# A change to a kernel

A Trainium2 kernel in raw Bass for eight cores. Each change is traced through the code before it is run; then its result is given, and at the end why.

## The inputs

From the reference program:

~~~python
D_MODEL = 1024
BATCH = 8
SEQ = 4096
DEPTH = 2
N_EVEN = (DEPTH + 1) // 2
N_ODD = DEPTH // 2
RMS_EPS = 1e-5
LN_EPS = 1e-5
D_FF = 4 * D_MODEL
GM_WIDTH = D_MODEL
GM_GROUPS = 8
GM_CH = GM_WIDTH // GM_GROUPS
GM_CHUNK = 128
SSM_D_INNER = D_MODEL
SSM_HEADDIM = 64
SSM_HEADS = SSM_D_INNER // SSM_HEADDIM
SSM_GROUPS = 4
SSM_STATE = 128
SSM_CONV = 4
SSD_CHUNK = 128
SSM_CONV_DIM = SSM_D_INNER + 2 * SSM_GROUPS * SSM_STATE
IN_EVEN = 2 * GM_WIDTH + SSM_D_INNER + SSM_CONV_DIM + SSM_HEADS
MIX_EVEN = GM_WIDTH + SSM_D_INNER
ATTN_HEADS = 16
ATTN_KV_HEADS = 2
ATTN_HEAD_DIM = 64
ATTN_WINDOW = 128
ATTN_BLOCK = ATTN_WINDOW
QKV_DIM = (ATTN_HEADS + 2 * ATTN_KV_HEADS) * ATTN_HEAD_DIM
kernel_name = "hybrid_gmlp_ssd_swa_sinks"
def setup_inputs(seed: int = 0) -> dict:
    key = jax.random.key(seed)
    ks = jax.random.split(key, 24)
    nrm = jax.random.normal
    f32 = jnp.float32
    dt0 = jnp.exp(jax.random.uniform(ks[10], (N_EVEN, SSM_HEADS), f32, np.log(1e-3), np.log(1e-1)))
    return {
        "x": nrm(ks[0], (BATCH, SEQ, D_MODEL), f32),
        "norm_mix_g": 1.0 + 0.02 * nrm(ks[1], (DEPTH, D_MODEL), f32),
        "norm_mlp_g": 1.0 + 0.02 * nrm(ks[2], (DEPTH, D_MODEL), f32),
        "final_norm_g": 1.0 + 0.02 * nrm(ks[3], (D_MODEL,), f32),
        "w_in_even": nrm(ks[4], (N_EVEN, D_MODEL, IN_EVEN), f32) * D_MODEL ** -0.5,
        "w_out_even": nrm(ks[5], (N_EVEN, MIX_EVEN, D_MODEL), f32) * MIX_EVEN ** -0.5,
        "gm_ln_g": 1.0 + 0.02 * nrm(ks[6], (N_EVEN, GM_WIDTH), f32),
        "gm_ln_b": 0.02 * nrm(ks[7], (N_EVEN, GM_WIDTH), f32),
        "gm_w_s": nrm(ks[8], (N_EVEN, GM_GROUPS, GM_CHUNK, GM_CHUNK), f32) * 0.5 * GM_CHUNK ** -0.5,
        "gm_b_s": 1.0 + 0.02 * nrm(ks[9], (N_EVEN, GM_GROUPS, GM_CHUNK), f32),
        "ssm_conv_w": nrm(ks[11], (N_EVEN, SSM_CONV, SSM_CONV_DIM), f32) * SSM_CONV ** -0.5,
        "ssm_conv_b": 0.02 * nrm(ks[12], (N_EVEN, SSM_CONV_DIM), f32),
        "ssm_dt_bias": dt0 + jnp.log(-jnp.expm1(-dt0)),
        "ssm_a_log": jnp.log(jax.random.uniform(ks[13], (N_EVEN, SSM_HEADS), f32, 1.0, 16.0)),
        "ssm_d": 1.0 + 0.1 * nrm(ks[14], (N_EVEN, SSM_HEADS), f32),
        "ssm_norm_g": 1.0 + 0.02 * nrm(ks[15], (N_EVEN, SSM_D_INNER), f32),
        "w_qkv": nrm(ks[16], (N_ODD, D_MODEL, QKV_DIM), f32) * D_MODEL ** -0.5,
        "b_qkv": 0.02 * nrm(ks[17], (N_ODD, QKV_DIM), f32),
        "w_o": nrm(ks[18], (N_ODD, ATTN_HEADS * ATTN_HEAD_DIM, D_MODEL), f32) * (ATTN_HEADS * ATTN_HEAD_DIM) ** -0.5,
        "b_o": 0.02 * nrm(ks[19], (N_ODD, D_MODEL), f32),
        "attn_sinks": 0.5 * nrm(ks[20], (N_ODD, ATTN_HEADS), f32),
        "w_up": nrm(ks[21], (DEPTH, D_MODEL, D_FF), f32) * D_MODEL ** -0.5,
        "w_down": nrm(ks[22], (DEPTH, D_FF, D_MODEL), f32) * D_FF ** -0.5,
    }
~~~

## The kernel

This version passes the check below. Parts that the changes do not touch are left out, as marked.

~~~python
import numpy as np
from contextlib import ExitStack
import concourse.bass as bass
import concourse.mybir as mybir
from concourse.bass_utils import run_bass_kernel_spmd
F32 = mybir.dt.float32
BF16 = mybir.dt.bfloat16
AF = mybir.ActivationFunctionType
ALU = mybir.AluOpType
AX = mybir.AxisListType
PP_GMIX0, PP_GMLP0, PP_GMIX1, PP_GMLP1 = 0, 8, 16, 24
PP_CONVW, PP_CONVB, PP_BQ, PP_BK, PP_NG, PP_LNG, PP_LNB = 32, 96, 112, 120, 121, 129, 137
# ... lines 13 to 24 left out
    def at(self, t, k=0):
        return self.sem, (t * self.per + k + 1) * self.unit
    def inc(self, t, k=0):
        assert self.given == t * self.per + k, (self.given, t, k)
        self.given += 1
        return self.sem, self.unit
# ... lines 31 to 50 left out
    for oc in range(16):
# ... lines 52 to 106 left out
        self.NT, self.nb, self.nw, self.twice = NT, nb, nw, twice
# ... lines 108 to 128 left out
def norm_order(NT):
    seq = [("a", 0, c) for c in range(4)]
    for t in range(NT):
        seq += [("b", t, c) for c in range(4)] + [("c", t, c) for c in range(4)]
        if t + 1 < NT:
# ... lines 134 to 143 stand in the diff
        return nc.dram_tensor(name, shape, dt, kind=kind).ap()
    def sb(name, shape, dt):
        return st.enter_context(nc.sbuf_tensor(name, shape, dt))
    def sig(name, per, unit=1):
        return Sig(nc, st, name, per, unit)
# ... lines 149 to 185 left out
    yTm = sb("yTm", [128, 8, 512], BF16)
    yTd = sb("yTd", [128, 8, 512], BF16)
# ... lines 188 to 190 left out
    ys = [sb("ys%d" % i, [128, 1024], BF16) for i in range(2)]
# ... lines 192 to 197 left out
    ident_bf = sb("ident_bf", [128, 128], BF16)
# ... lines 199 to 224 left out
    K = 1024
# ... lines 226 to 242 left out
    xcT = sview(8 * K, [16, 512], BF16)
    wT = [sview(8 * K + i * 4 * K, [16, 128], BF16) for i in range(2)]
    xtok = sview(24 * K, [4, 1024], BF16)
    mixB = sview(24 * K, [4, 8, 128], BF16)
    Btok = sview(32 * K, [4, 512], BF16)
    sz = sview(36 * K, [4, 1024], BF16)
# ... lines 249 to 256 left out
    aoT = sview(8 * K, [4, 8, 128], BF16)
    Pb = [sview(16 * K + i * K, [2, 256], BF16) for i in range(2)]
    PT = [sview(18 * K + i * K, [4, 128], BF16) for i in range(2)]
    attn = [sview(20 * K + i * 2 * K, [1024], BF16) for i in range(2)]
# ... lines 261 to 270 left out
    def bank16(b):
        return pairs[b // 2][:].bitcast(BF16)[:, (b % 2) * 1024:(b % 2 + 1) * 1024]
# ... lines 273 to 302 left out
    g_eps = sig("g_eps", 1)
# ... lines 304 to 317 stand in the diff
    p_sg = sig("p_sg", 16)
# ... lines 319 to 339 stand in the diff
    a_bo = sig("a_bo", 4)
# ... lines 341 to 347 stand in the diff
    v_co = sig("v_co", 5)
# ... lines 349 to 352 left out
    v_dt = sig("v_dt", 8)
# ... lines 354 to 356 left out
    v_wt = sig("v_wt", 16)
# ... lines 358 to 364 stand in the diff
    v_nm = sig("v_nm", 32)
    v_pt = sig("v_pt", 32)
# ... lines 367 to 369 left out
    v_at = sig("v_at", 4)
# ... lines 371 to 388 left out
    def ready_d(t, b):
        if t == 0 and b in SCALE_D:
            return d_scaled.at(SCALE_D.index(b))
        k = slots_d.slot(t, b)
        return d_cast[k].at(slots_d.cast(t, b)) if slots_d.is_cast(t, b) else d_fill[k].at(slots_d.fill(t, b))
    def kept_m(t, b):
# ... lines 395 to 400 stand in the diff
        if b < M_WOUT:
# ... lines 402 to 404 left out
        if b < M_KV:
            return p_mu[0].at(t, mlp_last_unit(b - M_MLP, 0))
        if b == M_KV:
            return p_q.at(t, 1)
# ... lines 409 to 421 left out
    def sync_program(sp):
        sp.dma_start(out=pp[:], in_=pp_d[:, :]).then_inc(*c_in[0].inc(0))
        sp.dma_start(out=bc[:, :, BC_BV:], in_=bc_d[:, BC_BV:].partition_broadcast(128)).then_inc(*c_in[1].inc(0))
        for c in range(4):
            sp.dma_start(out=h[0][:, c, :], in_=x_d[c * 128:(c + 1) * 128, :]).then_inc(*x0_in[c].inc(0))
        sp.dma_start(out=wdt_f, in_=w_in_d[:, 5120:5136].rearrange("(kc p) c -> p kc c", p=128)).then_inc(*c_in[4].inc(0))
        sp.dma_start(out=gmw_ld, in_=gmw_d.rearrange("g t s -> t g s")).then_inc(*c_in[2].inc(0))
        sp.dma_start(out=bs_f.unsqueeze(1), in_=gmb_d.partition_broadcast(128)).then_inc(*c_in[3].inc(0))
        sp.dma_start(out=bc[:, :, 0:BC_BV], in_=bc_d[:, 0:BC_BV].partition_broadcast(128)).then_inc(*c_in[5].inc(0))
# ... lines 431 to 434 left out
        def load_h(t):
# ... lines 436 to 438 left out
            sp.dma_start(out=h[t % 2][:], in_=x_d[t * 512:(t + 1) * 512, :].rearrange("(c p) d -> p c d", p=128)).then_inc(*h_in.inc(t - 1))
        def store_out(t):
            for c in range(4):
                sp.wait_ge(*v_fo.at(t, c))
                sp.dma_start(out=out_d[t * 512 + c * 128:t * 512 + (c + 1) * 128, :], in_=h[t % 2][:, c, :]).then_inc(*o_out[c].inc(t))
        def keep_m(t, b):
            if slots_m.is_kept(t, b):
                sp.wait_ge(*ready_m(t, b))
                k, n = slots_m.slot(t, b), 8 * cols_m[b]
                sp.dma_start(out=wscr_m[b, :, 0:n], in_=ring_m[k][:, 0:n]).then_inc(*m_kept[k].inc(slots_m.keep(t, b)))
        def keep_d(t, b):
            if slots_d.is_kept(t, b):
                sp.wait_ge(*ready_d(t, b))
                k = slots_d.slot(t, b)
                sp.dma_start(out=wscr_d[b], in_=ring_d[k][:]).then_inc(*d_kept[k].inc(slots_d.keep(t, b)))
        def refill_m(t, b):
            nxt = slots_m.after(t, b)
            if nxt and not slots_m.is_cast(*nxt):
                b2 = nxt[1]
                sp.wait_ge(*kept_m(1 if b2 in TWICE_M else 0, b2))
                if slots_m.is_kept(t, b):
                    sp.wait_ge(*kept_m(t, b))
                sp.wait_ge(*used_m(t, b))
                k, n = slots_m.slot(*nxt), 8 * cols_m[b2]
                sp.dma_start(out=ring_m[k][:, 0:n], in_=wscr_m[b2, :, 0:n]).then_inc(*m_fill[k].inc(slots_m.fill(*nxt)))
        def refill_d(t, b):
            nxt = slots_d.after(t, b)
            if nxt and not slots_d.is_cast(*nxt):
                b2 = nxt[1]
                sp.wait_ge(*kept_d(1 if b2 in TWICE_D else 0, b2))
                if slots_d.is_kept(t, b):
                    sp.wait_ge(*kept_d(t, b))
# ... lines 471 to 476 stand in the diff
                keep_d(t, b)
            if u == mlp_last_unit(b, 1):
                refill_d(t, b)
        for t in range(NT):
# ... lines 481 to 486 stand in the diff
                    for u in SIDE[name]:
# ... lines 488 to 503 left out
        for c in range(4):
            sp.wait_ge(*o_out[c].at(NT - 1))
    def pool_program(pool):
# ... lines 507 to 581 left out
        for t in range(NT):
            for name in NAMES:
# ... lines 584 to 591 left out
                elif name[0] == "g":
# ... lines 593 to 596 left out
                elif name[0] == "s":
                    tc, g = int(name[1]) - 1, int(name[2])
                    if g == 0:
# ... lines 600 to 606 stand in the diff
                    if g == 1:
# ... lines 608 to 613 left out
                    if g == 3:
                        pool.wait_ge(*v_pa.at(t, tc))
# ... lines 616 to 619 left out
                elif name == "bd":
# ... lines 621 to 623 left out
                    for c in range(4):
                        pool.wait_ge(*v_ny.at(nidx["c", t, c]))
# ... lines 626 to 641 left out
        final(NT - 1, 3)
# ... lines 643 to 657 stand in the diff
            if L:
# ... lines 659 to 661 left out
                elif t + 1 < NT and u - u % 2 in NEXT_WO:
                    pe.wait_ge(*v_wp.at(t + 1, 2 * NEXT_WO.index(u - u % 2) + u % 2))
                elif u >= 2:
# ... lines 665 to 670 left out
            if u == mlp_first_unit(blk, L):
# ... lines 672 to 678 stand in the diff
                else:
                    if r == 8:
                        pe.wait_ge(*a_hid[L].at(t, 8 * q + k))
                    m = pe.matmul(bk, lhsT=hid[:, k, what[1] * 128:(what[1] + 1) * 128], rhs=w[:, k, :], start=k == 0, stop=k == 7)
            m.then_inc(*p_mu[L].inc(t, u))
# ... lines 684 to 687 left out
        for c in range(4):
            norm_t("a", 0, c, free=v_nyt.at(c - 1) if c else None)
        for t in range(NT):
            for oc in range(16):
                w = view_m(t, M_XBC + oc // 4)
# ... lines 693 to 719 stand in the diff
                w = view_m(t, M_Z + n)
# ... lines 721 to 726 left out
                    pe.wait_ge(*a_z.at(t, i - 4))
# ... lines 728 to 751 stand in the diff
                        pe.transpose(out=bank(6 + g // 4)[:, (g % 4) * 128:(g % 4 + 1) * 128], in_=gmw_ld[:, g, :], identity=ident_f).then_inc(*gm_tr.inc(g))
# ... lines 753 to 758 left out
            for i in range(8):
# ... lines 760 to 763 left out
                for k in range(8):
                    m = pe.matmul(bank(i % 4), lhsT=w[:, k, (i % 4) * 128:(i % 4 + 1) * 128], rhs=yTm[:, k, :], start=k == 0, stop=k == 7)
# ... lines 766 to 772 stand in the diff
                        m = pe.matmul(bank(4)[:, 64 + tc * 16:64 + (tc + 1) * 16], lhsT=triu_f[:, 127:128].to_broadcast([128, 128]), rhs=dtA3[:, tc, 0:16], start=True, stop=True)
# ... lines 774 to 788 left out
            def gates(tc):
                cs = slice(tc * 128, (tc + 1) * 128)
                if tc:
                    pe.wait_ge(*v_wt.at(t, 4 * tc - 1))
                else:
                    pe.wait_ge(*a_v.at(t, 4))
                    pe.wait_ge(*a_xc.at(t, 15))
# ... lines 796 to 798 left out
            def decay(tc, g):
                cs = slice(tc * 128, (tc + 1) * 128)
# ... lines 801 to 804 left out
                pe.matmul(bank(1).rearrange("p (a b) -> p a b", b=128), lhsT=ident_bf[:], rhs=mneg[:].unsqueeze(1).to_broadcast([128, 4, 128]), start=True, stop=False)
                for hh in range(4):
                    m = pe.matmul(bank(1)[:, hh * 128:(hh + 1) * 128], lhsT=sel[:, 4 * g + hh:4 * g + hh + 1].to_broadcast([96, 128]), rhs=aS[:, cs], start=False, stop=hh == 3)
                m.then_inc(*p_sg.inc(t, i))
            def back(tc, g):
                cs = slice(tc * 128, (tc + 1) * 128)
# ... lines 811 to 818 stand in the diff
                        m = pe.matmul(o, lhsT=identD[:, hd, :], rhs=xtok[:, tc, hd * 64:(hd + 1) * 64], start=False, stop=True)
                    m.then_inc(*p_y.inc(t, tc))
                if g == 1:
                    if tc or t:
                        pe.wait_ge(*(g_pb.at(t, tc - 1) if tc else g_pb.at(t - 1, 3)))
                    pe.wait_ge(*(v_pa.at(t, tc - 1) if tc else v_gm.at(t, 7)))
                    for g2 in range(4):
                        m = pe.matmul(pairs[2][:, g2 * 256:(g2 + 1) * 256], lhsT=xcT[:, 12 + g2, cs], rhs=prev_bf[:, g2 * 256:(g2 + 1) * 256], start=True, stop=True)
                    m.then_inc(*p_z.inc(t, tc))
                if g == 2:
                    pe.wait_ge(*v_t.at(t, 3 * tc))
                    pe.wait_ge(*g_xw.at(t, tc))
# ... lines 831 to 842 stand in the diff
                if g % 2 == 0:
# ... lines 844 to 853 left out
            for s in range(1, 5):
                for g in range(4):
                    if s < 4:
                        decay(s, g)
# ... lines 858 to 865 stand in the diff
                    if tc == 0:
# ... lines 867 to 869 left out
                    if i == 0:
                        pe.wait_ge(*v_wt.at(t, 15))
                        pe.wait_ge(*g_gm.at(t, 7))
                    elif i == 2:
# ... lines 874 to 896 stand in the diff
            pt(t, "bd")
            norm_t("c", t, 3)
            w = view_m(t, M_KV)
# ... lines 900 to 906 stand in the diff
            pe.wait_ge(*v_mu[0].at(t, 60))
            for k in range(8):
                m = pe.matmul(bank(0), lhsT=w[:, k, 0:128], rhs=yTm[:, k, :], start=k == 0, stop=k == 7)
            m.then_inc(*p_q.inc(t, 1))
            pt(t, "kv")
            def query(i):
# ... lines 913 to 919 left out
                for k in range(8):
                    m = pe.matmul(bank(6 + i % 2), lhsT=w[:, k, (i % 4) * 128:(i % 4 + 1) * 128], rhs=yTm[:, k, :], start=k == 0, stop=k == 7)
                m.then_inc(*p_q.inc(t, 2 + i))
                pt(t, "q%d" % i)
            def project(tc, n):
                w = view_m(t, M_WO + n)
# ... lines 926 to 932 stand in the diff
                    pe.wait_ge(*(v_wp.at(0, 2 * (tc - 1) + n) if tc else a_q.at(0, 7 + n)))
# ... lines 934 to 945 stand in the diff
                if n < 32:
                    tc, hd, e = heads(n)
                    cs = slice(tc * 128, (tc + 1) * 128)
                    bk = bank(n % 2)
                    if n >= 2:
                        pe.wait_ge(*a_p.at(t, 2 * (n - 2) + 1))
# ... lines 952 to 957 left out
                    for i in range(2):
                        m = pe.matmul(bk[:, i * 256:(i + 1) * 256], lhsT=qT[64 * e:64 * e + 64, hd - 8 * e + i, cs], rhs=kT[64 * e:64 * e + 64, tc * 128:tc * 128 + 256], start=False, stop=i == 1)
                    m.then_inc(*p_sc.inc(t, n))
                if n >= 2:
                    i = n - 2
# ... lines 963 to 969 stand in the diff
                    m.then_inc(*p_pv.inc(t, i))
                if 0 <= n - 1 < 32:
# ... lines 972 to 1006 stand in the diff
        act.wait_ge(*c_in[1].at(0))
        act.activation(out=aneg[:], in_=bcv(BC_ALOG, 16), func=AF.Exp).then_inc(*set_act.inc(0))
        def norm_sq(q, t, c):
            i = nidx[q, t, c]
# ... lines 1011 to 1013 left out
            else:
# ... lines 1015 to 1021 stand in the diff
            if what[0] == "up":
                bk = bank(6 + u % 2 if L else u % 4)
                if L:
                    act.wait_ge(*p_mu[1].at(t, u))
# ... lines 1026 to 1029 left out
                act.activation(out=hid[:, what[1], :], in_=bk, func=AF.Square).then_inc(*a_hid[L].inc(t, 8 * q + what[1]))
# ... lines 1031 to 1051 left out
        for t in range(NT):
            def conv_in(oc):
                act.wait_ge(*p_in.at(t, oc))
                if oc >= 4:
                    act.wait_ge(*a_xc.at(t, oc - 4))
                act.activation(out=acc[oc % 4], in_=bank(oc % 4), func=AF.Identity, bias=ppc(PP_CONVB + oc), scale=ppc(PP_CONVW + 48 + oc)).then_inc(*a_cv.inc(t, oc))
            def conv_out(oc):
                act.wait_ge(*v_cv.at(t, 4 * oc + 3))
                act.activation(out=xcT[:, oc, :], in_=acc[oc % 4], func=AF.Silu).then_inc(*a_xc.inc(t, oc))
            for oc in range(16):
# ... lines 1062 to 1066 left out
                pt(t, "cv%d" % oc)
# ... lines 1068 to 1070 left out
            for i in range(8):
# ... lines 1072 to 1083 stand in the diff
                    if t == 0:
                        act.wait_ge(*gm_r.at(7))
                    act.wait_ge(*v_dt.at(t, 1))
# ... lines 1087 to 1089 left out
                    act.wait_ge(*v_dt.at(t, 6))
# ... lines 1091 to 1107 left out
            def exps(tc, g):
# ... lines 1109 to 1112 left out
                if i >= 2:
                    act.wait_ge(*v_wt.at(t, i - 2))
# ... lines 1115 to 1163 left out
            act.wait_ge(*p_q.at(t, 1))
# ... lines 1165 to 1168 left out
            def query(i):
                act.wait_ge(*p_q.at(t, 2 + i))
# ... lines 1171 to 1174 left out
            for n in range(34):
                held(t)
                if n < 32:
# ... lines 1178 to 1182 left out
                    for i in range(2):
                        act.activation(out=Pb[n % 2][:, i, :], in_=bank(n % 2)[:, i * 256:(i + 1) * 256], func=AF.Exp, bias=sl[:, 1, hd + i:hd + i + 1], scale=0.125, accum_out=sl[:, 2, hd + i:hd + i + 1]).then_inc(*a_p.inc(t, 2 * n + i))
                if n >= 8 and n % 8 == 0:
# ... lines 1186 to 1195 stand in the diff
                    norm_sq("d", t, n // 32)
                pt(t, "at%d" % n)
                if n < 5:
# ... lines 1199 to 1206 stand in the diff
                if i == 2:
# ... lines 1208 to 1215 left out
    def vector_program(dve):
# ... lines 1217 to 1229 left out
        def norm_y(q, t, c):
            i = nidx[q, t, c]
            src = xs[c % 2] if q == "a" and t else h[t % 2][:, c, :]
# ... lines 1233 to 1242 stand in the diff
            v.then_inc(*s)
        def scale_m(b):
            dve.wait_ge(*m_cast[b % NWM].at(b // NWM))
            scale(view_m(0, b), gain_m[b], m_scaled.inc(SCALE_M.index(b)))
        def scale_d(b):
            dve.wait_ge(*d_cast[b % NWD].at(b // NWD))
            scale(view_d(0, b), 24, d_scaled.inc(SCALE_D.index(b)))
# ... lines 1250 to 1252 left out
        def unit(t, u, L):
# ... lines 1254 to 1262 left out
            dve.wait_ge(*p_mu[L].at(t, u))
            if what[0] == "up":
                dve.tensor_scalar(out=bk, in0=bk, scalar1=0.0, scalar2=None, op0=ALU.max).then_inc(*v_mu[L].inc(t, u))
            else:
                if r == 8:
                    dve.wait_ge(*(added(t, 16 * q - 1, L) if q else v_wp.at(t, 7) if L else v_wo.at(t, 7)))
                hv = h[t % 2][:, what[1], what[2] * 512:(what[2] + 1) * 512]
                dve.tensor_tensor(out=hv, in0=bk, in1=hv, op=ALU.add).then_inc(*v_mu[L].inc(t, 8 * q + r - 8 if L else u))
# ... lines 1271 to 1296 left out
        for t in range(NT):
            for oc in range(16):
# ... lines 1299 to 1312 left out
                if oc == 12:
                    dve.wait_ge(*p_dt.at(t))
                    dve.tensor_tensor(out=dts[:, 0, :].rearrange("p (c h) -> p c h", h=16), in0=bank(5)[:, 0:64].rearrange("p (c h) -> p c h", h=16), in1=bcv(BC_DTB, 16).unsqueeze(1).to_broadcast([128, 4, 16]), op=ALU.add).then_inc(*v_dt.inc(t, 0))
# ... lines 1316 to 1323 stand in the diff
                    return pp[:, PP_CONVW + 16 * k:PP_CONVW + 16 * (k + 1)].unsqueeze(2).to_broadcast([128, 16, n])
# ... lines 1325 to 1348 left out
            for i in range(8):
                if i == 0:
                    dve.wait_ge(*a_dt.at(t, 1))
                    dve.scalar_tensor_tensor(out=dts[:, 4, :], in0=dts[:, 0, :], scalar=0.0, in1=dts[:, 3, :], op0=ALU.max, op1=ALU.add).then_inc(*v_dt.inc(t, 2))
                    dve.wait_ge(*v_dt.at(t, 2))
                    for r in range(3):
                        dve.tensor_tensor(out=dtA3[:, :, 32 * r:32 * r + 16], in0=dts[:, 4, :].rearrange("p (c h) -> p c h", h=16), in1=aneg[:].unsqueeze(1).to_broadcast([128, 4, 16]), op=ALU.mult).then_inc(*v_dt.inc(t, 3 + r))
# ... lines 1356 to 1378 left out
            for i in range(8):
# ... lines 1380 to 1386 left out
                elif tc:
                    layernorm(tc - 1)
                pt(t, "v%d" % i)
            layernorm(3)
# ... lines 1391 to 1402 stand in the diff
                    dve.wait_ge(*g_gm.at(t, g - 2))
                dve.scalar_tensor_tensor(out=acc[g % 2].rearrange("p (c t) -> p c t", t=128), in0=bank(4 + g % 2).rearrange("p (c t) -> p c t", t=128), scalar=ppc(PP_LNG + g), in1=gmR[:, g, :].unsqueeze(1).to_broadcast([128, 4, 128]), op0=ALU.mult, op1=ALU.add).then_inc(*v_gm.inc(t, g))
                if g == 0:
                    dve.wait_ge(*a_dt.at(t, 3))
                    dve.tensor_tensor(out=dts[:, 9, :], in0=dts[:, 9, :], in1=dts[:, 4, :], op=ALU.mult).then_inc(*v_dt.inc(t, 7))
# ... lines 1408 to 1410 left out
            for s in range(1, 5):
                tc = s - 1
                y_ = t1[tc % 2]
                for g in range(4):
                    if s < 4:
                        weights(s, g)
                    if g == 1:
                        dve.wait_ge(*p_z.at(t, tc))
                        dve.wait_ge(*a_dt.at(t, 5))
                        if tc >= 2:
                            dve.wait_ge(*a_bo.at(t, tc - 2))
                        dve.tensor_tensor(out=hs(y_), in0=hs(pairs[2][:]), in1=bc16(dts[:, 7, tc * 16:(tc + 1) * 16]), op=ALU.mult).then_inc(*v_t.inc(t, 3 * tc))
                    if g == 2:
                        dve.wait_ge(*v_t.at(t, 3 * tc))
                        dve.wait_ge(*p_y.at(t, tc))
                        dve.tensor_tensor(out=y_, in0=pairs[1][:], in1=y_, op=ALU.add).then_inc(*v_t.inc(t, 3 * tc + 1))
                        dve.wait_ge(*v_t.at(t, 3 * tc + 1))
                        dve.tensor_tensor(out=y_, in0=y_, in1=sz[:, tc, :], op=ALU.mult).then_inc(*v_t.inc(t, 3 * tc + 2))
                    if g == 3:
# ... lines 1430 to 1437 stand in the diff
            for tc in range(4):
                if tc:
                    norm_y("b", t, tc - 1)
                for n in range(2):
# ... lines 1442 to 1451 stand in the diff
            norm_e("b", t, 3)
            for u in range(64):
# ... lines 1454 to 1464 stand in the diff
            pt(t, "bd")
            norm_e("c", t, 3)
            dve.wait_ge(*p_q.at(t, 0))
# ... lines 1468 to 1479 left out
            for n in range(34):
# ... lines 1481 to 1491 left out
                if 0 <= n - 1 < 32:
# ... lines 1493 to 1496 left out
                    dve.tensor_copy(out=PT[i % 2], in_=bank16(2 + i % 2)[:, 0:512].rearrange("p (a b) -> p a b", b=128)).then_inc(*v_pt.inc(t, i))
                if n >= 9 and n % 8 == 1:
# ... lines 1499 to 1503 left out
                    dve.wait_ge(*a_p.at(t, 16 * tc + 15))
                    dve.tensor_tensor(out=sl[:, 5, :], in0=sl[:, 4, :], in1=sl[:, 2, :], op=ALU.add).then_inc(*v_sm.inc(t, tc))
                    dve.wait_ge(*v_sm.at(t, tc))
                    dve.reciprocal(out=sl[:, 5, :], in_=sl[:, 5, :]).then_inc(*v_rc.inc(t, tc))
# ... lines 1508 to 1521 stand in the diff
                if n < 5:
                    pt(t, "q%d" % (n + 3))
            for i in range(5):
# ... lines 1525 to 1527 left out
                if i == 1:
# ... lines 1529 to 1546 stand in the diff
        if NT == 1:
# ... lines 1548 to 1596 left out
~~~

## The check

Each version is built for the chip and then run in the instruction-level simulator with its race detector on. The run must end, and the outputs must be finite and agree with the reference within bounds. A version can fail by a data race, a semaphore race, a deadlock, NaN or inf, wrong values, a read of memory that it has not written, or a refusal by the build. The simulator fills memory that was never written with NaN and refuses most reads of bytes that still belong to an earlier tile.

## Change 1, to the kernel above

~~~diff
--- before.py
+++ after.py
@@ -134,10 +134,14 @@
             seq += [("a", t + 1, c) for c in range(4)]
         seq += [("d", t, c) for c in range(4)]
     return {k: i for i, k in enumerate(seq)}
+def by_dma(q, t, c):
+    return (q == "a" and t > 0) or (q == "b" and c < 3) or (q == "c" and c < 2) or q == "d"
 def build(NT=8):
     nc = bass.Bass("TRN2", target_bir_lowering=False)
     st = ExitStack()
     nidx = norm_order(NT)
+    turned = [[k for k in sorted(nidx, key=nidx.get) if nidx[k] % 2 == i and by_dma(*k)] for i in range(2)]
+    by_pe = [k for k in sorted(nidx, key=nidx.get) if not by_dma(*k)]
     slots_m = Slots(NT, NBM, NWM, TWICE_M)
     slots_d = Slots(NT, NBD, NWD, TWICE_D)
     def dram(name, shape, dt, kind):
@@ -304,14 +308,15 @@
     v_ny = sig("v_ny", 1)
     p_nt = sig("p_nt", 1)
     v_nyt = sig("v_nyt", 1)
+    y_tr = [sig("y_tr%d" % i, 1, 16) for i in range(2)]
+    x_tr = sig("x_tr", 12, 16)
+    b_tr = [sig("b_tr%d" % i, 1, 16) for i in range(4)]
     p_mu = [sig("p_mu%d" % i, 64) for i in range(2)]
     v_mu = [sig("v_mu0", 64), sig("v_mu1", 32)]
     a_hid = [sig("a_hid%d" % i, 32) for i in range(2)]
     a_rl = sig("a_rl", 32)
     p_in = sig("p_in", 40)
     p_dt = sig("p_dt", 1)
-    p_xt = sig("p_xt", 4)
-    p_bt = sig("p_bt", 2)
     p_ac = sig("p_ac", 2)
     p_gm = sig("p_gm", 8)
     p_cb = sig("p_cb", 4)
@@ -319,21 +324,18 @@
     p_y = sig("p_y", 4)
     p_z = sig("p_z", 4)
     p_s = sig("p_s", 4)
-    p_bo = sig("p_bo", 4)
     p_wo = sig("p_wo", 8)
     p_q = sig("p_q", 10)
     p_sc = sig("p_sc", 32)
     p_pt = sig("p_pt", 32)
     p_pv = sig("p_pv", 32)
-    p_ao = sig("p_ao", 4)
+    p_ao = sig("p_ao", 1)
     p_wp = sig("p_wp", 8)
     a_cv = sig("a_cv", 16)
     a_xc = sig("a_xc", 16)
     a_z = sig("a_z", 8)
     a_u = sig("a_u", 8)
     a_v = sig("a_v", 8)
-    a_xt = sig("a_xt", 4)
-    a_bt = sig("a_bt", 2)
     a_dt = sig("a_dt", 6)
     a_e = sig("a_e", 16)
     a_sq = sig("a_sq", 4)
@@ -341,7 +343,8 @@
     a_q = sig("a_q", 9)
     a_p = sig("a_p", 64)
     a_es = sig("a_es", 4)
-    a_ao = sig("a_ao", 4)
+    a_ao = sig("a_ao", 1)
+    ao_tr = [sig("ao_tr%d" % i, 1, 16) for i in range(3)]
     a_fs = sig("a_fs", 4)
     v_cv = sig("v_cv", 64)
     v_tl = sig("v_tl", 16)
@@ -358,7 +361,6 @@
     v_t = sig("v_t", 12)
     v_pa = sig("v_pa", 4)
     g_rg = sig("g_rg", 4)
-    v_mb = sig("v_mb", 4)
     v_wo = sig("v_wo", 8)
     v_v = sig("v_v", 1)
     v_mx = sig("v_mx", 32)
@@ -395,6 +397,14 @@
         return m_kept[slots_m.slot(t, b)].at(slots_m.keep(t, b))
     def kept_d(t, b):
         return d_kept[slots_d.slot(t, b)].at(slots_d.keep(t, b))
+    def turned_at(q, t, c):
+        k = q, t, c
+        if by_dma(*k):
+            return y_tr[nidx[k] % 2].at(turned[nidx[k] % 2].index(k))
+        return v_nyt.at(by_pe.index(k))
+    def rows_read(i):
+        k = [x for x in nidx if nidx[x] == i][0]
+        return turned_at(*k) if by_dma(*k) else p_nt.at(by_pe.index(k))
     def used_m(t, b):
         if b < M_V:
             return p_in.at(t, 4 * b + 3)
@@ -471,6 +481,42 @@
                 sp.wait_ge(*used_d(t, b))
                 k = slots_d.slot(*nxt)
                 sp.dma_start(out=ring_d[k][:], in_=wscr_d[b2]).then_inc(*d_fill[k].inc(slots_d.fill(*nxt)))
+        def turn(q, t, c):
+            i = nidx[q, t, c]
+            sp.wait_ge(*v_ny.at(i))
+            if q == "a":
+                sp.wait_ge(*p_q.at(t - 1, 9))
+            elif q == "b":
+                sp.wait_ge(*v_wt.at(t, 15))
+                sp.wait_ge(*p_s.at(t, 3))
+            elif q == "c":
+                sp.wait_ge(*p_mu[0].at(t, 55))
+            elif t:
+                sp.wait_ge(*p_mu[1].at(t - 1, 55))
+            yT = yTd if q == "d" else yTm
+            sp.dma_start_transpose(out=yT[:, :, c * 128:(c + 1) * 128], in_=ys[i % 2][:]).then_inc(*y_tr[i % 2].inc(turned[i % 2].index((q, t, c))))
+        def turns(t, name):
+            if name[:2] == "cv" and 1 <= int(name[2:]) <= 12:
+                j = int(name[2:]) - 1
+                sp.wait_ge(*a_xc.at(t, j))
+                out = xtok[:, :, j * 128:(j + 1) * 128] if j < 8 else Btok[:, :, (j - 8) * 128:(j - 7) * 128]
+                sp.dma_start_transpose(out=out, in_=xcT[:, j, :]).then_inc(*x_tr.inc(t, j))
+            if name in ("s23", "s33", "s43", "wo1"):
+                tc = ("s23", "s33", "s43", "wo1").index(name)
+                sp.wait_ge(*a_bo.at(t, tc))
+                sp.dma_start_transpose(out=mixB[:, tc, :, :], in_=sz[:, tc, :]).then_inc(*b_tr[tc].inc(t))
+            if name in ("wo1", "wo2", "wo3"):
+                turn("b", t, int(name[2]) - 1)
+            if name in ("b61", "b63"):
+                turn("c", t, int(name[1:]) // 2 - 30)
+            if name in ("at10", "at18", "at26"):
+                tc = int(name[2:]) // 8 - 1
+                sp.wait_ge(*v_at.at(t, tc))
+                sp.dma_start_transpose(out=aoT[:, tc, :, :], in_=attn[tc % 2][:]).then_inc(*ao_tr[tc].inc(t))
+            if name in ("at7", "at15", "at23", "at31") and t + 1 < NT:
+                turn("a", t + 1, int(name[2:]) // 8)
+            if name in ("at33", "tl1", "tl2", "tl3"):
+                turn("d", t, ("at33", "tl1", "tl2", "tl3").index(name))
         def side(t, u):
             b = mlp_unit(u, 1)[1]
             if u == mlp_first_unit(b, 1):
@@ -481,6 +527,7 @@
             for name in NAMES:
                 for b in FIRST[name]:
                     keep_m(t, b)
+                turns(t, name)
                 for b in LAST[name]:
                     refill_m(t, b)
                 if t:
@@ -600,7 +647,7 @@
                         if tc == 0:
                             pool.wait_ge(*p_in.at(t, 39))
                             pool.wait_ge(*v_dt.at(t, 7))
-                        pool.wait_ge(*a_xt.at(t, tc))
+                            pool.wait_ge(*x_tr.at(t, 11))
                         if tc >= 2:
                             pool.wait_ge(*p_s.at(t, tc - 2))
                         pool.tensor_tensor(out=hs(xw[tc % 2]), in0=hs(xtok[:, tc, :]), in1=bc16(dts[:, 9, tc * 16:(tc + 1) * 16]), op=ALU.mult).then_inc(*g_xw.inc(t, tc))
@@ -643,15 +690,15 @@
     def tensor_program(pe):
         pe.wait_ge(*set_pool.at(2))
         def norm_t(q, t, c, free=None):
-            i = nidx[q, t, c]
+            i, p = nidx[q, t, c], by_pe.index((q, t, c))
             pe.wait_ge(*v_ny.at(i))
             if free:
                 pe.wait_ge(*free)
-            if i >= 2:
-                pe.wait_ge(*v_nyt.at(i - 2))
+            if p >= 2:
+                pe.wait_ge(*v_nyt.at(p - 2))
             for j in range(8):
-                m = pe.transpose(out=bank16(3 if q == "a" else 4 + i % 2)[:, j * 128:(j + 1) * 128], in_=ys[i % 2][:, j * 128:(j + 1) * 128], identity=ident_bf[:])
-            m.then_inc(*p_nt.inc(i))
+                m = pe.transpose(out=bank16(3 if q == "a" else 4 + p % 2)[:, j * 128:(j + 1) * 128], in_=ys[i % 2][:, j * 128:(j + 1) * 128], identity=ident_bf[:])
+            m.then_inc(*p_nt.inc(p))
         def unit(t, u, L):
             q, blk, what = mlp_unit(u, L)
             r = u % 16
@@ -672,7 +719,7 @@
                 pe.wait_ge(*ready)
             yT = yTd if L else yTm
             if u == 0:
-                pe.wait_ge(*v_nyt.at(nidx["d" if L else "b", t, 3]))
+                pe.wait_ge(*turned_at("d" if L else "b", t, 3))
             for k in range(8):
                 if what[0] == "up":
                     m = pe.matmul(bk, lhsT=w[:, k, (r % 4) * 128:(r % 4 + 1) * 128], rhs=yT[:, k, :], start=k == 0, stop=k == 7)
@@ -693,27 +740,25 @@
                 if oc % 4 == 0:
                     pe.wait_ge(*ready_m(t, M_XBC + oc // 4))
                 if oc == 0:
-                    pe.wait_ge(*v_nyt.at(nidx["a", t, 3]))
+                    pe.wait_ge(*turned_at("a", t, 3))
                 if oc >= 4:
                     pe.wait_ge(*v_cv.at(t, 4 * (oc - 4) + 3))
                     pe.wait_ge(*v_tl.at(t, oc - 4))
                 elif t:
-                    pe.wait_ge(*(a_p.at(t - 1, 61), a_p.at(t - 1, 63), v_pt.at(t - 1, 30), a_ao.at(t - 1, 3))[oc])
+                    pe.wait_ge(*(a_p.at(t - 1, 61), a_p.at(t - 1, 63), v_pt.at(t - 1, 30), a_ao.at(t - 1))[oc])
                 for k in range(8):
                     m = pe.matmul(bank(oc % 4), lhsT=w[:, k, (oc % 4) * 128:(oc % 4 + 1) * 128], rhs=yTm[:, k, :], start=k == 0, stop=k == 7)
                 m.then_inc(*p_in.inc(t, oc))
                 if oc == 10:
                     if t:
-                        pe.wait_ge(*v_nyt.at(nidx["d", t - 1, 3]))
+                        pe.wait_ge(*turned_at("d", t - 1, 3))
                     else:
                         pe.wait_ge(*set_dve.at(1))
-                        pe.wait_ge(*v_nyt.at(nidx["a", 0, 3]))
+                        pe.wait_ge(*turned_at("a", 0, 3))
                     for tc in range(4):
                         for k in range(8):
                             m = pe.matmul(bank(5)[:, tc * 16:(tc + 1) * 16], lhsT=yTm[:, k, tc * 128:(tc + 1) * 128], rhs=wdt[:, k, :], start=k == 0, stop=k == 7)
                     m.then_inc(*p_dt.inc(t))
-                if t and oc == 1:
-                    norm_t("d", t - 1, 3)
                 pt(t, "cv%d" % oc)
             for i in range(8):
                 n, tc = divmod(i, 4)
@@ -728,24 +773,6 @@
                 for k in range(8):
                     m = pe.matmul(bank(i % 4), lhsT=yTm[:, k, tc * 128:(tc + 1) * 128], rhs=w[:, k, :], start=k == 0, stop=k == 7)
                 m.then_inc(*p_in.inc(t, 16 + i))
-                if i == 0:
-                    pe.wait_ge(*v_dt.at(t, 0))
-                if i < 4:
-                    cs = slice(i * 128, (i + 1) * 128)
-                    pe.wait_ge(*a_xc.at(t, 7))
-                    if i >= 2:
-                        pe.wait_ge(*a_xt.at(t, i - 2))
-                    for j in range(8):
-                        m = pe.transpose(out=bank16(4 + i % 2)[:, j * 128:(j + 1) * 128], in_=xcT[:, j, cs], identity=ident_bf[:])
-                    m.then_inc(*p_xt.inc(t, i))
-                elif i < 6:
-                    pe.wait_ge(*a_xc.at(t, 11))
-                    pe.wait_ge(*a_xt.at(t, i - 2))
-                    for c in range(2):
-                        cs = slice((2 * (i - 4) + c) * 128, (2 * (i - 4) + c + 1) * 128)
-                        for g in range(4):
-                            m = pe.transpose(out=bank16(4 + i % 2)[:, (4 * c + g) * 128:(4 * c + g + 1) * 128], in_=xcT[:, 8 + g, cs], identity=ident_bf[:])
-                    m.then_inc(*p_bt.inc(t, i - 4))
                 if t == 0 and i == 2:
                     pe.wait_ge(*c_in[2].at(0))
                     for g in range(8):
@@ -766,7 +793,6 @@
                 m.then_inc(*p_in.inc(t, 24 + i))
                 if i == 4:
                     pe.wait_ge(*v_dt.at(t, 5))
-                    pe.wait_ge(*a_bt.at(t, 1))
                     for tc in range(4):
                         pe.matmul(bank(4)[:, tc * 16:(tc + 1) * 16], lhsT=triu_f[:], rhs=dtA3[:, tc, 0:16], start=True, stop=True)
                     for tc in range(4):
@@ -811,8 +837,8 @@
                 if g == 0:
                     pe.wait_ge(*v_wt.at(t, 4 * tc + 3))
                     pe.wait_ge(*(v_t.at(t, 3 * (tc - 1) + 1) if tc else a_v.at(t, 7)))
-                    if tc >= 2:
-                        pe.wait_ge(*v_mb.at(t, tc - 2))
+                    if tc == 0:
+                        pe.wait_ge(*x_tr.at(t, 11))
                     for hd in range(16):
                         o = pairs[1][:, hd * 64:(hd + 1) * 64]
                         pe.matmul(o, lhsT=wT[tc % 2][:, hd, :], rhs=xtok[:, tc, hd * 64:(hd + 1) * 64], start=True, stop=False)
@@ -831,12 +857,6 @@
                     for g2 in range(4):
                         m = pe.matmul(pairs[2][:, g2 * 256:(g2 + 1) * 256], lhsT=Btok[:, tc, g2 * 128:(g2 + 1) * 128], rhs=xw[tc % 2][:, g2 * 256:(g2 + 1) * 256], start=True, stop=True)
                     m.then_inc(*p_s.inc(t, tc))
-            def gated(tc):
-                pe.wait_ge(*a_bo.at(t, tc))
-                pe.wait_ge(*v_t.at(t, 3 * min(tc + 1, 3) + 1))
-                for j in range(8):
-                    m = pe.transpose(out=bank16(2)[:, j * 128:(j + 1) * 128], in_=sz[:, tc, j * 128:(j + 1) * 128], identity=ident_bf[:])
-                m.then_inc(*p_bo.inc(t, tc))
             for g in range(8):
                 if g == 0:
                     gates(0)
@@ -858,8 +878,6 @@
                     back(s - 1, g)
                     if s < 4 and g == 0:
                         gates(s)
-                    if s >= 2 and g == 3:
-                        gated(s - 2)
                     pt(t, "s%d%d" % (s, g))
             for tc in range(4):
                 for n in range(2):
@@ -874,23 +892,18 @@
                         pe.wait_ge(*v_t.at(t, 10))
                     elif i >= 3:
                         pe.wait_ge(*v_wo.at(t, i - 3))
-                    pe.wait_ge(*v_mb.at(t, tc))
+                    if n == 0:
+                        pe.wait_ge(*b_tr[tc].at(t))
                     for k in range(16):
                         w = view_m(t, M_WOUT + 2 * n + k // 8)
                         a = guT[:, k, tc * 128:(tc + 1) * 128] if k < 8 else mixB[:, tc, k - 8, :]
                         m = pe.matmul(bank((0, 1, 3)[i % 3]), lhsT=a, rhs=w[:, k % 8, :], start=k == 0, stop=k == 15)
                     m.then_inc(*p_wo.inc(t, i))
-                if tc == 1:
-                    gated(3)
-                if tc:
-                    norm_t("b", t, tc - 1, free=v_pa.at(t, 3))
                 pt(t, "wo%d" % tc)
             pt(t, "ab")
-            norm_t("b", t, 3)
+            norm_t("b", t, 3, free=v_pa.at(t, 3))
             for u in range(64):
                 unit(t, u, 0)
-                if u in (61, 63):
-                    norm_t("c", t, (u - 61) // 2)
                 pt(t, "b%d" % u)
             pt(t, "bc")
             norm_t("c", t, 2)
@@ -900,7 +913,7 @@
             pe.wait_ge(*ready_m(t, M_KV))
             pe.wait_ge(*v_mu[0].at(t, 61))
             for tc in range(4):
-                pe.wait_ge(*v_nyt.at(nidx["c", t, max(tc, 2)]))
+                pe.wait_ge(*turned_at("c", t, max(tc, 2)))
                 for k in range(8):
                     m = pe.matmul(bank(1)[:, tc * 128:(tc + 1) * 128], lhsT=yTm[:, k, tc * 128:(tc + 1) * 128], rhs=w[:, k, 128:256], start=k == 0, stop=k == 7)
             m.then_inc(*p_q.inc(t, 0))
@@ -926,7 +939,7 @@
                 if tc == 0:
                     pe.wait_ge(*ready_m(t, M_WO + n))
                 if n == 0:
-                    pe.wait_ge(*a_ao.at(t, tc))
+                    pe.wait_ge(*(ao_tr[tc].at(t) if tc < 3 else a_ao.at(t)))
                 if t:
                     pe.wait_ge(*hidden_free(t - 1, NEXT_WO[tc] - 2 + n, 1))
                 else:
@@ -934,12 +947,12 @@
                 for k in range(8):
                     m = pe.matmul(bank(6 + n), lhsT=aoT[:, tc, k, :], rhs=w[:, k, :], start=k == 0, stop=k == 7)
                 m.then_inc(*p_wp.inc(t, 2 * tc + n))
-            def heads_t(tc):
-                pe.wait_ge(*v_at.at(t, tc))
-                pe.wait_ge(*v_pt.at(t, 8 * tc + 9 if tc < 3 else 31))
+            def heads_t():
+                pe.wait_ge(*v_at.at(t, 3))
+                pe.wait_ge(*v_pt.at(t, 31))
                 for j in range(8):
-                    m = pe.transpose(out=bank16(3)[:, j * 128:(j + 1) * 128], in_=attn[tc % 2][:, j * 128:(j + 1) * 128], identity=ident_bf[:])
-                m.then_inc(*p_ao.inc(t, tc))
+                    m = pe.transpose(out=bank16(3)[:, j * 128:(j + 1) * 128], in_=attn[1][:, j * 128:(j + 1) * 128], identity=ident_bf[:])
+                m.then_inc(*p_ao.inc(t))
             for i in range(3):
                 query(i)
             for n in range(34):
@@ -963,7 +976,7 @@
                     tc, hd, e = heads(i)
                     pe.wait_ge(*v_pt.at(t, i))
                     if i % 8 == 0:
-                        pe.wait_ge(*(v_at.at(t, tc - 1) if tc else v_nyt.at(nidx["c", t, 3])))
+                        pe.wait_ge(*(v_at.at(t, tc - 1) if tc else turned_at("c", t, 3)))
                     for x in range(2):
                         for hf in range(2):
                             m = pe.matmul(pairs[2][:, (hd + x) * 64:(hd + x + 1) * 64], lhsT=PT[i % 2][:, 2 * x + hf, :], rhs=vtok[:, tc + hf, e * 64:(e + 1) * 64], start=hf == 0, stop=hf == 1)
@@ -972,35 +985,22 @@
                     i = n - 1
                     pe.wait_ge(*a_p.at(t, 2 * i + 1))
                     pe.wait_ge(*(v_pt.at(t, i - 2) if i >= 2 else v_mu[0].at(t, 62 + i)))
-                    if i % 8 == 3 and i > 8:
-                        pe.wait_ge(*a_ao.at(t, i // 8 - 1))
-                    if i % 8 == 7 and t + 1 < NT:
-                        pe.wait_ge(*v_nyt.at(nidx["a", t + 1, i // 8]))
                     for e in range(2):
                         for hf in range(2):
                             m = pe.transpose(out=bank16(2 + i % 2)[:, (2 * e + hf) * 128:(2 * e + hf + 1) * 128], in_=Pb[i % 2][:, e, hf * 128:(hf + 1) * 128], identity=ident_bf[:])
                     m.then_inc(*p_pt.inc(t, i))
-                if n >= 11 and n % 8 == 3:
-                    heads_t(n // 8 - 1)
                 if n >= 13 and n % 8 in (5, 6):
                     project(n // 8 - 1, n % 8 - 5)
-                if n % 8 == 7 and t + 1 < NT:
-                    norm_t("a", t + 1, n // 8, free=v_pt.at(t, n - 2))
                 pt(t, "at%d" % n)
                 if n < 5:
                     query(n + 3)
             for i in range(5):
                 if i == 0:
-                    heads_t(3)
+                    heads_t()
                 if i == 1:
                     project(3, 0)
                     project(3, 1)
-                    norm_t("d", t, 0, free=v_at.at(t, 3))
-                    norm_t("d", t, 1)
                 pt(t, "tl%d" % i)
-                if i == 2:
-                    norm_t("d", t, 2)
-        norm_t("d", NT - 1, 3)
         for u in range(64):
             unit(NT - 1, u, 1)
     def scalar_program(act):
@@ -1015,7 +1015,7 @@
                 act.wait_ge(*(v_wo.at(t, 2 * c + 1) if q == "b" else v_mu[0].at(t, 57 + 2 * c) if q == "c" else v_wp.at(t, 2 * c + 1)))
                 src = h[t % 2][:, c, :]
             if i >= 2:
-                act.wait_ge(*p_nt.at(i - 2))
+                act.wait_ge(*rows_read(i - 2))
             act.activation(out=ys[i % 2][:], in_=src, func=AF.Square, accum_out=nss[:, i % 4:i % 4 + 1]).then_inc(*a_nsq.inc(i))
         def unit(t, u, L):
             q, blk, what = mlp_unit(u, L)
@@ -1072,12 +1072,6 @@
                 n, tc = divmod(i, 4)
                 act.wait_ge(*p_in.at(t, 16 + i))
                 act.activation(out=sz[:, tc, n * 512:(n + 1) * 512], in_=bank(i % 4), func=AF.Silu).then_inc(*a_z.inc(t, i))
-                if i < 4:
-                    act.wait_ge(*p_xt.at(t, i))
-                    act.activation(out=xtok[:, i, :], in_=bank16(4 + i % 2), func=AF.Copy).then_inc(*a_xt.inc(t, i))
-                elif i < 6:
-                    act.wait_ge(*p_bt.at(t, i - 4))
-                    act.activation(out=Btok[:, 2 * (i - 4):2 * (i - 4) + 2, :], in_=bank16(4 + i % 2).rearrange("p (c n) -> p c n", n=512), func=AF.Copy).then_inc(*a_bt.inc(t, i - 4))
                 pt(t, "z%d" % i)
             for i in range(8):
                 if i == 0:
@@ -1186,10 +1180,6 @@
                     tc = n // 8 - 1
                     act.wait_ge(*v_sk.at(t, tc))
                     act.activation(out=ast[:, tc % 2, 4, :], in_=ast[:, tc % 2, 3, :], func=AF.Exp).then_inc(*a_es.inc(t, tc))
-                if n >= 11 and n % 8 == 3:
-                    tc = n // 8 - 1
-                    act.wait_ge(*p_ao.at(t, tc))
-                    act.activation(out=aoT[:, tc, :, :], in_=bank16(3).rearrange("p (j t) -> p j t", t=128), func=AF.Copy).then_inc(*a_ao.inc(t, tc))
                 if n % 8 == 4 and t + 1 < NT:
                     norm_sq("a", t + 1, n // 8)
                 if n in (30, 32):
@@ -1199,8 +1189,8 @@
                     query(n + 3)
             for i in range(5):
                 if i == 0:
-                    act.wait_ge(*p_ao.at(t, 3))
-                    act.activation(out=aoT[:, 3, :, :], in_=bank16(3).rearrange("p (j t) -> p j t", t=128), func=AF.Copy).then_inc(*a_ao.inc(t, 3))
+                    act.wait_ge(*p_ao.at(t))
+                    act.activation(out=aoT[:, 3, :, :], in_=bank16(3).rearrange("p (j t) -> p j t", t=128), func=AF.Copy).then_inc(*a_ao.inc(t))
                 if i == 2:
                     norm_sq("d", t, 2)
                 pt(t, "tl%d" % i)
@@ -1233,10 +1223,9 @@
             dve.wait_ge(*g_nrs.at(i))
             dve.tensor_scalar(out=ys[i % 2][:], in0=src, scalar1=nrs[:, i % 4:i % 4 + 1], scalar2=None, op0=ALU.mult).then_inc(*v_ny.inc(i))
         def norm_e(q, t, c):
-            i = nidx[q, t, c]
-            dve.wait_ge(*p_nt.at(i))
-            yT = yTd if q == "d" else yTm
-            dve.tensor_copy(out=yT[:, :, c * 128:(c + 1) * 128], in_=bank16(3 if q == "a" else 4 + i % 2).rearrange("p (j t) -> p j t", t=128)).then_inc(*v_nyt.inc(i))
+            p = by_pe.index((q, t, c))
+            dve.wait_ge(*p_nt.at(p))
+            dve.tensor_copy(out=yTm[:, :, c * 128:(c + 1) * 128], in_=bank16(3 if q == "a" else 4 + p % 2).rearrange("p (j t) -> p j t", t=128)).then_inc(*v_nyt.inc(p))
         def scale(w, base, s):
             for k in range(8):
                 v = dve.tensor_scalar(out=w[:, k, :], in0=w[:, k, :], scalar1=gains[:, base + k:base + k + 1], scalar2=None, op0=ALU.mult)
@@ -1316,8 +1305,6 @@
                 if oc == 13:
                     dve.wait_ge(*v_dt.at(t, 0))
                     dve.scalar_tensor_tensor(out=dts[:, 1, :], in0=dts[:, 0, :], scalar=-1.0, in1=dts[:, 0, :], op0=ALU.mult, op1=ALU.max).then_inc(*v_dt.inc(t, 1))
-                if t and oc == 1:
-                    norm_e("d", t - 1, 3)
                 pt(t, "cv%d" % oc)
             for i in range(8):
                 def tap(k, n):
@@ -1391,12 +1378,11 @@
             def weights(tc, g):
                 dve.wait_ge(*a_e.at(t, 4 * tc + g))
                 dve.wait_ge(*p_cb.at(t, tc))
+                if tc == 0 and g == 0:
+                    dve.wait_ge(*x_tr.at(t, 11))
                 if tc >= 2:
                     dve.wait_ge(*p_y.at(t, tc - 2))
                 dve.tensor_tensor(out=wT[tc % 2][:, 4 * g:4 * g + 4, :], in0=Eb[g % 2].rearrange("p (h l) -> p h l", l=128), in1=bank(0)[:, g * 128:(g + 1) * 128].unsqueeze(1).to_broadcast([128, 4, 128]), op=ALU.mult).then_inc(*v_wt.inc(t, 4 * tc + g))
-            def mixed(tc):
-                dve.wait_ge(*p_bo.at(t, tc))
-                dve.tensor_copy(out=mixB[:, tc, :, :], in_=bank16(2).rearrange("p (j t) -> p j t", t=128)).then_inc(*v_mb.inc(t, tc))
             for g in range(8):
                 dve.wait_ge(*p_gm.at(t, g))
                 if g >= 2:
@@ -1430,8 +1416,6 @@
                         dve.wait_ge(*p_s.at(t, tc))
                         dve.wait_ge(*g_pm.at(t, tc))
                         dve.tensor_tensor(out=prevT[:], in0=pairs[2][:], in1=prevT[:], op=ALU.add).then_inc(*v_pa.inc(t, tc))
-                        if tc:
-                            mixed(tc - 1)
                     pt(t, "s%d%d" % (s, g))
             if t:
                 dve.wait_ge(*h_in.at(t - 1))
@@ -1442,10 +1426,6 @@
                     dve.wait_ge(*p_wo.at(t, 2 * tc + n))
                     hv = h[t % 2][:, tc, n * 512:(n + 1) * 512]
                     dve.tensor_tensor(out=hv, in0=bank((0, 1, 3)[(2 * tc + n) % 3]), in1=hv, op=ALU.add).then_inc(*v_wo.inc(t, 2 * tc + n))
-                    if tc == 1 and n == 1:
-                        mixed(3)
-                if tc:
-                    norm_e("b", t, tc - 1)
                 pt(t, "wo%d" % tc)
             norm_y("b", t, 3)
             pt(t, "ab")
@@ -1454,11 +1434,8 @@
                 unit(t, u, 0)
                 if u in (60, 62):
                     norm_y("c", t, u // 2 - 30)
-                if u == 62:
-                    norm_e("c", t, 0)
                 pt(t, "b%d" % u)
             norm_y("c", t, 2)
-            norm_e("c", t, 1)
             pt(t, "bc")
             norm_y("c", t, 3)
             norm_e("c", t, 2)
@@ -1508,14 +1485,12 @@
                     dve.wait_ge(*v_rc.at(t, tc))
                     dve.wait_ge(*p_pv.at(t, 8 * tc + 7))
                     if tc >= 2:
-                        dve.wait_ge(*p_ao.at(t, tc - 2))
+                        dve.wait_ge(*ao_tr[tc - 2].at(t))
                     dve.tensor_tensor(out=hs(attn[tc % 2]), in0=hs(pairs[2][:]), in1=bc16(sl[:, 5, :]), op=ALU.mult).then_inc(*v_at.inc(t, tc))
                 if n >= 14 and n % 8 in (6, 7):
                     project(n // 8 - 1, n % 8 - 6)
                 if n % 8 == 6 and t + 1 < NT:
                     norm_y("a", t + 1, n // 8)
-                if n % 8 == 7 and t + 1 < NT:
-                    norm_e("a", t + 1, n // 8)
                 if n == 32:
                     norm_y("d", t, 0)
                 pt(t, "at%d" % n)
@@ -1529,18 +1504,12 @@
                     held(t)
                     project(3, 0)
                     project(3, 1)
-                    if t:
-                        dve.wait_ge(*p_mu[1].at(t - 1, 55))
-                    norm_e("d", t, 0)
-                    norm_e("d", t, 1)
                 if i == 2:
                     norm_y("d", t, 2)
                 pt(t, "tl%d" % i)
                 if i == 2:
                     held(t)
-                    norm_e("d", t, 2)
                     norm_y("d", t, 3)
-        norm_e("d", NT - 1, 3)
         if NT >= 2:
             for c in range(4):
                 final(NT - 2, c)
~~~

### Trace

1. Hunks in order.
- `by_dma`, `turned`, `by_pe`: split the norm transposes between SP DMA and TensorE.
- Signals: `y_tr[2]`, `x_tr`, `b_tr[4]`, `ao_tr[3]` added; `p_xt`, `p_bt`, `p_bo`, `a_xt`, `a_bt`, `v_mb` removed; `p_ao` and `a_ao` become one per tile.
- `turned_at`, `rows_read`: helpers for those waits.
- SP: `turn` and `turns` issue transposes into `yTm`, `yTd`, `xtok`, `Btok`, `mixB`, `aoT`.
- Pool: `g_xw` waits `x_tr`.
- PE: `norm_t` numbered by `p`, banks 3, 4, 5; `unit` u=0, cv0, cv10, KV and PV waits changed; xtok, Btok, gated, most heads and most norm transposes removed.
- ACT: norm_sq waits `rows_read(i - 2)`; PSUM evacuations removed.
- DVE: `norm_e` by `p`; `mixed` removed; `weights(0,0)` waits `x_tr`; `attn` reuse waits `ao_tr`.

2. Order of increments. `norm_order` gives a(0) 0..3 at i=0..3, then for t=0 b at 4..7, c at 8..11, a(1) at 12..15, d at 16..19. SP issues b0, b1, b2 at wo1..wo3, c0, c1 at b61, b63, a(1) at at7..at31, d at at33, tl1..tl3. On `y_tr[0]` that is b0, b2, c0, a0, a2, d0, d2; on `y_tr[1]` b1, c1, a1, a3, d1, d3. Issue order matches `turned`, given that `NAMES` (left out) follows the `pt` order. Can two share one semaphore in flight? i+2 needs `v_ny(i+2)`, behind ACT's `rows_read(i)`, the full count of the earlier DMA. No overlap.

3. Shapes and streams. `ys` [128,1024] goes to [128,8,128], `xcT[:, j, :]` [128,512] to [128,4,128], `sz[:, tc, :]` [128,1024] to [128,8,128]. All are bf16, end in SBUF and are issued from SP, so they meet the Trainium skill's DMA transpose rules (HWDGE, 2-byte, one transposing stream).

4. `x_tr`: twelve DMAs share one semaphore. Can a wait pass early? Every wait is `x_tr.at(t, 11)`, that is 12(t+1)*16, reachable only when all twelve have added 16. Tile t+1 starts its DMAs after `a_xc(t+1,0)`, far past those waits. `wT` (8K to 16K) overlays `xcT` rows 0..7; `weights(0,0)` waits `x_tr.at(t, 11)` before the first overwrite. Closed. Early writes into 24K to 36K during the conv phase could meet views whose lines are left out; that stays open.

5. `mixB[:, tc]` overlays `xtok[:, tc]`. The PE reader ends at `p_y(tc)`, which `v_t(3*tc+1)` awaits; v_t(3*tc+2) on the gated product follows. The path from there to `a_bo(tc)`, and Pool's `g_xw(tc)`, run through left-out lines. No printed fault. PE reads `mixB[:, tc]` after `b_tr[tc].at(t)`. The `v_mb` wait removed from `back` protected the transposes of `gated` in bank 2, and `gated` is gone; `v_t(3*(tc-1)+1)` covers `pairs[1]`.

6. PSUM for `norm_t`. At t=0 b3 is p=4 (bank 4), c2 p=5 (bank 5), c3 p=6 (bank 4). b3 has `free=v_pa.at(t, 3)`, covering both banks of `pairs[2]`; c3 waits `v_nyt(4)`. At t=1 b3 is p=7 (bank 5), c2 p=8 (bank 4), c3 p=9. Closed.

7. Deadlock. At s23 SP waits `a_bo(0)`; the old PE waited for it before `pt(t, "s23")` too. wo1 waits `a_bo(3)` as old `gated(3)` did. PE's tc=3 needs `b_tr[3]`, issued at wo1 before `turn("b", t, 0)`, which needs only `v_wo(1)` behind `b_tr[0]`. at33 waits `p_mu[1].at(t-1, 55)`; the old DVE waited for that at tl1, so it may come one or two names earlier than before. `SIDE` is left out; no printed cycle.

8. Now each reader of a whole `yT`. The old single wait on chunk 3 covered all chunks because one DVE queue evacuated them. Does one wait on chunk 3 still cover chunks 0..2 when three come by DMA? Take "a" for t+1=1 (i=12..15): cv0 waits `y_tr[1]` for a3, which includes a1. a2 is on `y_tr[0]`. ACT's norm_sq d0 (i=16, n=30) waits `rows_read(14)` = a2, and d1 waits a3; the later ACT `a_ao` is awaited by PE in `project(3, 0)`. a2 is therefore complete. Closed through ACT.

9. "c": the KV matmul for tc=1 waits `turned_at("c", t, 2)`. c1 is i=9. PE already ran `norm_t("c", t, 3)`, whose `v_ny(11)` follows ACT's `rows_read(9)`. c0 is covered by c2's norm. Closed.

10. "b" at t=0: b0 i=4, b1 i=5, b2 i=6 by DMA, b3 i=7 by PE. PE at unit 0: `pe.wait_ge(*turned_at("d" if L else "b", t, 3))`, that is `v_nyt` at p=4. Its matmul reads `rhs=yT[:, k, :]`, all 512 columns. What orders the DMA of b2, `yT[:, :, 256:384]`?
- `v_nyt(4)` follows `p_nt(4)`, which follows `v_ny(7)`, `v_pa(t,3)` and `v_nyt(2)`.
- `v_ny(7)` follows norm_sq(7), which waits `rows_read(5)` = b1. b1's own norm chain gives nothing about b2.
- b0 is covered by norm_sq(6) waiting `rows_read(4)`.
- The first waiter on b2 is norm_sq(8) for c0, waiting `rows_read(6)`. It also waits `v_mu[0].at(t, 57)`, long after unit 0.
So no printed wait places the full count of `y_tr[0]` for b2 before unit 0.

11. Could b2 be ordered without a semaphore? It is issued at wo3 after `v_ny(6)`, while PE goes on through `norm_t("b", t, 3)`, which does not depend on it. Nothing on PE waits on a later transpose either. The Trainium skill says the ordering available for a DMA is its completion semaphore. Left-out lines in `unit` are unchanged and cannot name `y_tr`, a new signal. The DMA write of yTm columns 256:384 and PE's reads are unordered, in tile 0.

12. "d": unit 0 for L=1 waits d3 on `y_tr[1]` (with d1). d2 is on `y_tr[0]`, and its first direct waiter is norm_sq of the next b0. The same gap, unless both DMAs use the same engines, since the semaphore write is strongly ordered per engine. It would be met later than step 10.

13. `aoT`: `project` waits `ao_tr[tc]` for tc<3 and `a_ao` for 3; `attn[0]` reuse waits `ao_tr[0]`, `attn[1]` reuse `ao_tr[1]`. The tc=3 transpose reads `attn[1]` after `v_at(3)`. Closed.

14. Weighing: the missing order for b2 exists in tile 0 on every schedule, and a race detector need not see bad timing to report it. The possible d2 gap is second; open overlays and the at33 wait are weaker. If it went undetected, stale columns could give wrong values, but the race is met first. The forecast is a data race on `yTm` between SP's b2 transpose and TensorE's unit 0.

Verdict before the run: it fails with a data race (chance of passing: 8 in 100).

### Result

The version failed with a data race.

~~~text
RaceCondition: Single-core race (core 0)
READ(yTm) without proper synchronization with prior op WRITE(yTm) that updates y_tr0 to 32, but this READ only waited on y_tr0 >= 16. The prior op is SDMA packets on HWDGE queue of SP (qSPDynamicHW) engines 0,1,2,3,4,5,6,7,8,9,10,11,12,13,14,15 (#40 on engine 0).
Prior Instruction I-37967 :  SP DmaTransposeAnt out=[dt.bfloat16@yTm_set+256:[[4096, 128], [512, 8], [1, 128]]] in=[dt.bfloat16@ys0_set:[[1024, 128], [1, 1024]]] tile_src_rows=16 tile_src_cols=128  update:S[y_tr0]+=16
Current Instruction I-1039 :  PE Matmult out=[dt.float32@ps0_set:[[1024, 128], [1, 512]]] in=[dt.bfloat16@yTm_set:[[4096, 128], [1, 512]], dt.bfloat16@rm2_set:[[4096, 128], [1, 128]]] start_tensor_calc=True stop_tensor_calc=False tile_size=(128, 128) tile_position=(0, 0) 
~~~

## Trying a fix

Step 10 already found this fault. `I-37967` is SP's b2 transpose, writing `yTm` from column 256 and taking `y_tr0` to 32; `I-1039`, a TensorE unit-0 matmul, had waited only for b0's 16. Step 12's possible d2 gap would be the same slip; one added wait in `unit` serves both.

~~~diff
--- before.py
+++ after.py
@@ -720,4 +720,5 @@
             yT = yTd if L else yTm
             if u == 0:
+                pe.wait_ge(*turned_at("d" if L else "b", t, 2))
                 pe.wait_ge(*turned_at("d" if L else "b", t, 3))
             for k in range(8):
~~~

Chunk 2 is always a DMA on `y_tr[0]`, so its full count now precedes unit 0 for both values of `L`; chunks 0 and 1 are already ordered through `rows_read`. SP issues b2 at `wo3` and d2 at `tl2`, before TensorE needs them, so the wait should close no cycle. What remains are faults the race hid: SP's `at33` wait for `p_mu[1]`, and early transposes into `xtok` and `Btok` over left-out views. A pass is more likely than not. Chance of passing: 69 in 100.

The patched version passed the check.

The run confirms that chunk 2 was the missing order and that no second fault stops this check; the patched version was not run on a chip. The added wait cures the fault and takes back none of the transposes. TensorE now also holds unit 0 until b2 or d2 has landed, which is the order its matmuls need. The d2 half was not tested alone, so it is not proven. The two faults that the forecast feared did not show.

## Why change 1 failed

The deciding rule comes from the Trainium skill's DMA page: data has landed only once that DMA's full completion count has arrived. In the passing kernel one DVE queue copied all four chunks, and each `v_nyt` value was reached in order, so chunk 3's count covered the others. A chip is likely exposed too: no printed line shows a wait before unit 0 on the semaphore of a DMA issued after b2, though what `ready` holds is left out. Stale columns would give wrong values (not run).

The trace in hindsight. The forecast was right. Step 10 decided it, with the chunk, the buffer and the missing count; step 11 excluded other ordering.

Step 7 is false where it says `turn("b", t, 0)` "needs only `v_wo(1)`": its printed waits are the `v_ny` count of b0 (`v_ny.at(4)` in tile 0), which lies behind `v_wo(1)` but needs b0's norm as well, and `v_wt.at(t, 15)` and `p_s.at(t, 3)`. No cycle follows from that.

If the d2 gap of step 12 exists, it is closed by the same added wait in the patched version. For a chip, if d2 and d3 both run on the 16 engines that the message lists for b2, d3's full count covers d2, because each engine's semaphore write lands after all its earlier writes.

The patched version's pass under this simulator also settles the doubts on early writes in step 4, the `sz` path in step 5 and the at33 wait in step 7, all of which rested on left-out lines. It settles nothing about the chip.

To carry over. When copies on one in-order engine are replaced by DMAs on several semaphores, whether or not one chunk stays on the old engine, check that each reader of the whole buffer is ordered after every chunk's completion, by its own wait or through another engine's, since the last chunk's count alone need not cover the rest.
